# A change to a kernel

A Trainium2 kernel in Tile. Each change is traced through the code before it is run; then its result is given, and at the end why.

## The inputs

From the reference program:

~~~python
D_MODEL = 1024
BATCH = 1
SEQ = 1024
DEPTH = 1
MIX_A = D_MODEL // 2
MIX_B = D_MODEL - MIX_A
CHUNK = 128
A_GROUPS = 4
A_GROUP_DIM = MIX_A // A_GROUPS
B_HEAD_DIM = 64
B_HEADS = MIX_B // B_HEAD_DIM
LORA_W = 64
LORA_A = 64
LORA_G = 160
RWKV_COLS = 3 * MIX_B + LORA_W + LORA_A + LORA_G
IN_COLS = 2 * MIX_A + RWKV_COLS
FFN_HIDDEN = ((8 * D_MODEL + 3 * 256 - 1) // (3 * 256)) * 256
ALPHA = (2 * DEPTH) ** 0.25
BETA = (8 * DEPTH) ** -0.25
LN_EPS = 1e-5
GN_EPS = 64e-5
kernel_name = "hybrid_gmlp_rwkv7_deepnorm_adaln"
_drawn_inputs = setup_inputs
def setup_inputs(seed: int = 0) -> dict:
    key = jax.random.key(seed)
    ks = jax.random.split(key, 32)
    L, D = DEPTH, D_MODEL
    f32 = jnp.float32
    nrm = lambda k, shape, s: jax.random.normal(k, shape, f32) * s
    return {
        "x": nrm(ks[0], (BATCH, SEQ, D), 1.0),
        "c": nrm(ks[1], (BATCH, D), 1.0),
        "emb_ln_g": 1.0 + nrm(ks[2], (D,), 0.05),
        "emb_ln_b": nrm(ks[3], (D,), 0.02),
        "w_ada": nrm(ks[4], (L, D, 6 * D), 0.5 * D ** -0.5),
        "b_ada": nrm(ks[5], (L, 6 * D), 0.02),
        "w_in": nrm(ks[6], (L, D, IN_COLS), D ** -0.5),
        "mu_shift": jax.random.uniform(ks[7], (L, RWKV_COLS), f32),
        "sg_ln_g": 1.0 + nrm(ks[8], (L, MIX_A), 0.05),
        "sg_ln_b": nrm(ks[9], (L, MIX_A), 0.02),
        "w_s": nrm(ks[10], (L, A_GROUPS, CHUNK, CHUNK), CHUNK ** -0.5),
        "b_s": 1.0 + nrm(ks[11], (L, A_GROUPS, CHUNK), 0.1),
        "w0": jax.random.uniform(ks[12], (L, MIX_B), f32, -6.0, 1.0),
        "w_up": nrm(ks[13], (L, LORA_W, MIX_B), LORA_W ** -0.5),
        "a0": nrm(ks[14], (L, MIX_B), 0.1),
        "a_up": nrm(ks[15], (L, LORA_A, MIX_B), LORA_A ** -0.5),
        "g_up": nrm(ks[16], (L, LORA_G, MIX_B), LORA_G ** -0.5),
        "k_k": 0.85 + nrm(ks[17], (L, MIX_B), 0.05),
        "k_a": 1.0 + nrm(ks[18], (L, MIX_B), 0.05),
        "r_k": nrm(ks[19], (L, B_HEADS, B_HEAD_DIM), 0.1),
        "lnx_g": 1.0 + nrm(ks[20], (L, MIX_B), 0.05),
        "lnx_b": nrm(ks[21], (L, MIX_B), 0.02),
        "w_out": nrm(ks[22], (L, D, D), BETA * D ** -0.5),
        "ln1_g": 1.0 + nrm(ks[23], (L, D), 0.05),
        "ln1_b": nrm(ks[24], (L, D), 0.02),
        "w_ffn_in": nrm(ks[25], (L, D, 2 * FFN_HIDDEN), D ** -0.5),
        "w_ffn_out": nrm(ks[26], (L, FFN_HIDDEN, D), BETA * FFN_HIDDEN ** -0.5),
        "ln2_g": 1.0 + nrm(ks[27], (L, D), 0.05),
        "ln2_b": nrm(ks[28], (L, D), 0.02),
    }
def setup_inputs(seed=0):
    import zlib
    import numpy as np
    out = dict(_drawn_inputs(seed))
    spreads = {}
    factors = {'emb_ln_b': 2.949,
     'b_ada': 4.681,
     'sg_ln_g': 29.054,
     'sg_ln_b': 64.0,
     'b_s': 6.948,
     'w_up': 8.0,
     'a0': 8.0,
     'a_up': 2.76,
     'k_k': 61.137,
     'k_a': 8.0,
     'r_k': 3.532,
     'lnx_g': 28.231,
     'lnx_b': 64.0,
     'ln1_b': 2.848,
     'ln2_b': 2.741}
    for name, (base, spread) in spreads.items():
        noise = np.random.default_rng([zlib.crc32(name.encode()), seed]).standard_normal(out[name].shape)
        drawn = base * np.exp(spread * noise) if base else spread * noise
        out[name] = __import__('jax').numpy.asarray(drawn.astype(out[name].dtype))
    for name, factor in factors.items():
        out[name] = (out[name] * factor).astype(out[name].dtype)
    return out
~~~

## The kernel

This version passes the check below. Parts that the changes do not touch are left out, as marked.

~~~python
import math
from contextlib import ExitStack
import concourse.bass as bass
import concourse.tile as tile
from concourse import mybir
from concourse.masks import make_identity
from concourse._compat import with_exitstack
F32 = mybir.dt.float32
F32R = mybir.dt.float32r
F16 = mybir.dt.float16
AF = mybir.ActivationFunctionType
ALU = mybir.AluOpType
PSUM = bass.MemoryType.PSUM
DRAM = bass.MemoryType.DRAM
P = 128
S = 1024
D = 1024
NK = D // P
MIX = 512
FFN = 2816
NF = FFN // P
NH = NF // 2
# ... lines 23 to 28 left out
LAG = 24
# ... lines 30 to 35 left out
NZ = 7
MIXN = 3
FILLM = 6
WABUF = 4
XBUF = 14
NA = 1
NBB = 2
HRI = 1
WLV = (0,)
NM = 3
# ... lines 46 to 51 stand in the diff
GDEL = 7
TP2 = 7
TP3 = 8
E0 = 1
E1 = 2
E2 = 1
E3 = 1
EB = 0
H2V = (0, 1, 2, 3)
A1G = (0, 2)
# ... lines 62 to 70 left out
W4, W5 = 8, 4
# ... lines 72 to 74 left out
def kernel_body(ctx, tc, inp, out, dbg=None):
    nc = tc.nc
    dbg = dbg or {}
    V, A, G, T = nc.vector, nc.scalar, nc.gpsimd, nc.tensor
# ... lines 79 to 82 left out
    def f(ap):
        return ap.bitcast(F32)
    const = ctx.enter_context(tc.tile_pool(name="const", bufs=1))
    dram = ctx.enter_context(tc.tile_pool(name="dram", bufs=1, space=DRAM))
    wp = ctx.enter_context(tc.tile_pool(name="wp", bufs=5))
    psA = ctx.enter_context(tc.tile_pool(name="psA", bufs=3, space=PSUM))
    psR = ctx.enter_context(tc.tile_pool(name="psR", bufs=5, space=PSUM))
# ... lines 90 to 94 left out
    ca = actx.enter_context(tc.tile_pool(name="ca", bufs=1))
# ... lines 96 to 101 left out
    def cst(shape, name, pool=None, dt=F32):
        return (pool or const).tile(shape, dt, tag=name, name=name)
# ... lines 104 to 111 left out
    with tc.using_default_side("right"):
        hp = hctx.enter_context(tc.tile_pool(name="hp", bufs=1))
    hh = hp.tile([P, NK, S], F32R, tag="hh", name="hh")
    hl = hp.tile([P, NK, S], F32R, tag="hl", name="hl")
    ra = actx.enter_context(tc.tile_pool(name="ra", bufs=1))
    lora = ra.tile([P, S], F32, tag="lora", name="lora")
    wup = ra.tile([P, MIX], F32, tag="wup", name="wup")
    rkv = actx.enter_context(tc.tile_pool(name="rkv", bufs=NZ))
    sctx = ExitStack()
    st = sctx.enter_context(tc.tile_pool(name="st", bufs=1))
    xs = []
    for t in range(8):
# ... lines 124 to 126 left out
        xs.append(x)
# ... lines 128 to 137 left out
    vecs += [("g1", inp["ln1_g"][0]), ("b1", inp["ln1_b"][0]), ("mu", inp["mu_shift"][0][0:1792]),
# ... lines 139 to 142 left out
    for i, (n, ap) in enumerate(vecs):
        if len(ap.shape) == 2:
            r, w = ap.shape
            src = ap
        elif ap.shape[0] % P == 0:
            r, w = ap.shape[0] // P, P
            src = ap.rearrange("(r w) -> r w", w=w)
        else:
            r, w = 1, ap.shape[0]
            src = ap.rearrange("(r w) -> r w", w=w)
# ... lines 153 to 156 left out
        loads.append((stg[nrow:nrow + r, o:o + w], src))
# ... lines 158 to 165 left out
    s1c, b1c, s2c, b2c = (cst([P, NK], n) for n in ("s1c", "b1c", "s2c", "b2c"))
# ... lines 167 to 169 left out
    def ln_stats(pool, src, n, eps, rstd, nmean, tag):
        st = pool.tile([P, n // 512, 6], F32, tag=tag + "st", name=tag + "st")
        for i in range(n // 512):
            V.bn_stats(out=st[:, i, :], in_=src[:, i * 512:(i + 1) * 512])
        mv = pool.tile([P, 2], F32, tag=tag + "mv", name=tag + "mv")
        V.bn_aggr(out=mv, in_=st)
        ve = pool.tile([P, 1], F32, tag=tag + "ve", name=tag + "ve")
        V.tensor_scalar(out=ve, in0=mv[:, 1:2], scalar1=eps, scalar2=None, op0=ALU.add)
        i = G.tensor_tensor(out=rstd, in0=ve, in1=nhalf[:, 0:1], op=ALU.pow)
        return i, V.scalar_tensor_tensor(out=nmean, in0=mv[:, 0:1], scalar=-1.0, in1=rstd, op0=ALU.mult, op1=ALU.mult)
    def wload(src, n):
        wr = wp.tile([P, NK, n], F32, tag="w", name="wr")
        nc.sync.dma_start(wr, src.rearrange("(k p) n -> p k n", p=P))
        return wr
    def wsplit(wr, eng=V, alloc=None):
        shape = [int(s) for s in wr.shape]
        alloc = alloc or (lambda name: wp.tile(shape, F32R, tag="w", name=name))
        wh = alloc("wh")
        A.activation(wh, wr, AF.Copy)
        wl = alloc("wl")
        eng.tensor_tensor(out=wl, in0=wr, in1=f(wh), op=ALU.subtract)
        return wh, wl
    def mm_ws(w, xh, xl, m, alloc, name="mm", res=None):
        wh, wl = w
        res = [] if res is None else res
        for hf in range(2):
            cs = slice(hf * 512, hf * 512 + 512)
            ps = alloc(name)
            res.append(ps)
            for k in range(NK):
                T.matmul(ps[0:m, :], wh[:, k, 0:m], xh[:, k, cs], start=(k == 0), stop=False)
                T.matmul(ps[0:m, :], wh[:, k, 0:m], xl[:, k, cs], start=False, stop=False)
                T.matmul(ps[0:m, :], wl[:, k, 0:m], xh[:, k, cs], start=False, stop=(k == NK - 1))
# ... lines 203 to 212 left out
    def ada(b, pool):
        acc = pool.tile([P, 1024], F32, tag="acc", name="acc", bufs=2)
        for k in range(NK):
# ... lines 216 to 232 left out
        o = slice(4 * b, 4 * b + 4)
        V.scalar_tensor_tensor(out=s1c[:, o], in0=m[:, 1, :], scalar=1.0, in1=cl("eg", 4 * b, 4), op0=ALU.add, op1=ALU.mult)
        V.scalar_tensor_tensor(out=b1c[:, o], in0=m[:, 1, :], scalar=1.0, in1=cl("eb", 4 * b, 4), op0=ALU.add, op1=ALU.mult)
        V.tensor_tensor(out=b1c[:, o], in0=b1c[:, o], in1=m[:, 0, :], op=ALU.add)
    with sctx:
# ... lines 238 to 241 left out
        A.activation(csl, ct, AF.Tanh, scale=0.5)
        V.tensor_scalar(out=csl, in0=csl, scalar1=0.5, scalar2=0.5, op0=ALU.mult, op1=ALU.add)
        V.tensor_tensor(out=csl, in0=csl, in1=ct, op=ALU.mult)
        def hrs(hf):
# ... lines 246 to 249 left out
            for k in range(NK):
# ... lines 251 to 253 left out
                if k % 4:
                    A.activation(hr[hf][k // 2][:, k % 2, :], pt, AF.Copy)
# ... lines 256 to 259 left out
        inx = lambda name: st.tile([P, NK, P], F32R, tag="x", name=name, bufs=XBUF)
        mods = [ada(b, st) for b in range(2)]
        for k in range(NK):
            if k == 4:
                wfirst.append((wload(w_in[:, 2560:2688], P), P))
            next(mods[0])
            for dst, src in loads[0:NSML]:
                nc.sync.dma_start(dst, src)
# ... lines 268 to 278 left out
        wfirst.append((wload(w_in[:, 2688:2816], P), P))
        wr = wp.tile([P, NK, 96], F32, tag="w", name="wr")
        for i in range(3):
            nc.sync.dma_start(wr[:, :, 32 * i:32 * i + 32], w_in[:, 2816:2848].rearrange("(k p) n -> p k n", p=P))
        wfirst.append((wr, 96))
        wfirst = [(wsplit(w, V if i in WLV else G, None if i else inx), m) for i, (w, m) in enumerate(wfirst)]
        pfirst = [[None, None] for _ in range(3)]
        def some(i, hf, k0, k1):
# ... lines 287 to 289 left out
            cs, ps = slice(hf * 512, hf * 512 + 512), pfirst[i][hf][0:m, :]
            for k in range(k0, k1):
                T.matmul(ps, wh[:, k, 0:m], hh[:, k, cs], start=(k == 0), stop=False)
                T.matmul(ps, wh[:, k, 0:m], hl[:, k, cs], start=False, stop=False)
                T.matmul(ps, wl[:, k, 0:m], hh[:, k, cs], start=False, stop=(k == NK - 1))
        def makeh(b, hf, g=None, n0=0):
            for k in range(4 * b, 4 * b + 4):
                cs, hk = slice(hf * 512, hf * 512 + 512), hr[hf][k // 2][:, k % 2, :]
                A.activation(hh[:, k, cs], hk, AF.Identity, bias=b1c[:, k:k + 1], scale=s1c[:, k:k + 1])
                late = [G.tensor_scalar(out=hk, in0=hk, scalar1=s1c[:, k:k + 1], scalar2=b1c[:, k:k + 1],
                                        op0=ALU.mult, op1=ALU.add),
                        (G if k % 4 == HLG else V).tensor_tensor(out=hl[:, k, cs], in0=hk, in1=f(hh)[:, k, cs], op=ALU.subtract)]
                if g and k % 4 >= n0:
                    tc.keep_in_program_order(late[1])
                    next(g, None)
            return late
        drain(mods[0])
        makeh(0, 0, mods[1], NA)
        for i in range(4):
            if i == HRI:
                hrs(1)
                for _ in range(NM):
# ... lines 312 to 319 left out
        for hf in range(2):
            late = makeh(1, hf)
            for i in range(3):
                some(i, hf, 4, NK)
        G.tensor_scalar(out=omu, in0=cl("mu", 0, 15), scalar1=-1.0, scalar2=1.0, op0=ALU.mult, op1=ALU.add)
# ... lines 325 to 328 left out
        for i in late:
            masks.enter_context(tc.issue_after(i.ins if hasattr(i, 'ins') else i))
        with masks:
# ... lines 332 to 349 left out
            for h0 in (0, 64):
                hs = slice(h0, h0 + 64)
# ... lines 352 to 374 left out
            for e in range(2):
                G.tensor_copy(msk2[:, e, :], msk)
                pp = slice(64 * e, 64 * e + 64)
# ... lines 378 to 387 left out
        def sx(shape, name, dt=F32):
            return st.tile(shape, dt, tag="x", name=name, bufs=XBUF)
# ... lines 390 to 395 left out
        def shift(pp, z0, z1, m, mi):
            mu, om = cl("mu", mi), omu[:, mi:mi + 1]
            bd = rkv.tile([P, 1], F32, tag="bd", name="bd", bufs=2)
            A.activation(bd[0:m], pp[0][0:m, 511:512], AF.Copy, scale=mu[0:m])
            for ps, z in ((pp[0], z0), (pp[1], z1)):
                A.activation(z[0:m, :], ps[0:m, :], AF.Copy, scale=om[0:m])
# ... lines 402 to 411 left out
        for z, w in ((gda, S), (gua, MIX)):
            hi, lo = sx([P, w], "ghi", F32R), sx([P, w], "glo", F32R)
            A.activation(hi, z, AF.Copy)
            V.tensor_tensor(out=lo, in0=z, in1=f(hi), op=ALU.subtract)
            parts.append((hi, lo))
        for z, w, rs in ((gdb, S, slice(32, 64)), (gub, MIX, slice(64, 96))):
            r3 = sx([96, w], "gr3", F32R)
            A.activation(r3, z, AF.Copy)
            V.tensor_tensor(out=r3[rs], in0=z[rs], in1=f(r3)[rs], op=ALU.subtract)
            parts.append(r3)
        (gdh, gdl), (guh, gul), gd3, gu3 = parts
        for q in range(4):
            for hf in range(2):
                ts, qs = slice(hf * 512, hf * 512 + 512), slice(q * P, (q + 1) * P)
# ... lines 426 to 431 left out
                A.activation(go, pg, AF.Copy)
# ... lines 433 to 435 left out
        G.affine_select(out=wsr, in_=wsr, pattern=[[0, 4], [-1, P]], compare_op=ALU.is_ge, fill=0.0,
                        base=0, channel_multiplier=1)
# ... lines 438 to 452 left out
        V.tensor_scalar(out=cgd, in0=cgd, scalar1=0.5, scalar2=None, op0=ALU.mult)
# ... lines 454 to 457 left out
    rw = mctx.enter_context(tc.tile_pool(name="rw", bufs=1))
# ... lines 459 to 461 left out
    def rt(n, tag, name=None, shape=None, bufs=None, dt=F32):
        return rw.tile(shape or [P, n], dt, tag=tag, name=name or tag, bufs=bufs)
    def proj(q, res):
        for i, nm in enumerate("rkv"):
# ... lines 466 to 470 left out
            res.append((z0, z1))
# ... lines 472 to 474 left out
    def rwkv(q, hf, zr, zk, zv, carry):
        def rs(shape, tag, name=None, dt=F32, bufs=2):
            return rw.tile(shape, dt, tag=tag, name=name or tag, bufs=bufs)
        ts = slice(hf * 512, hf * 512 + 512)
        r, k, v = zr[hf], zk[hf], zv[hf]
        qs = slice(q * P, (q + 1) * P)
# ... lines 481 to 483 left out
        A.activation(sq, k, AF.Square, scale=cl("k_k", q))
        ps = pst("pw")
        T.matmul(ps, wup[0:64, qs], lora[0:64, ts], start=True, stop=True)
        u = rt(512, "t1", "u")
        A.activation(u, ps, AF.Tanh, bias=hw0[:, q:q + 1], scale=0.5)
        G.tensor_scalar(out=u, in0=u, scalar1=1.0, scalar2=None, op0=ALU.add)
        cg = rt(512, "t2", "cg")
        for i in (0, 256):
            V.tensor_tensor_scan(cg[:, i:i + 256], smask, u[:, i:i + 256], 0.0, ALU.mult, ALU.add)
        Pp = rt(0, "Pp", shape=[P, 8, C + 1])
# ... lines 494 to 496 left out
        A.activation(Pi, cg, AF.Exp, scale=0.5 * KAPPA)
        pC = rt(8, "pC", bufs=2)
        V.tensor_copy(pC, Pp[:, :, C])
        for _ in range(E0):
# ... lines 501 to 505 left out
        V.tensor_scalar(out=n8, in0=ps[:, 0:8], scalar1=1e-24, scalar2=None, op0=ALU.max)
        G.tensor_tensor(out=n8, in0=n8, in1=nhalf[:, 0:8], op=ALU.pow)
        nb = rt(0, "t3", "nb", shape=[P, 4, P])
        A.activation(nb.rearrange("p t (h j) -> p (t h) j", h=2), n8.unsqueeze(2).to_broadcast([P, 8, C]), AF.Copy)
# ... lines 510 to 512 left out
        A.activation(a2, ps, AF.Tanh, bias=ha0[:, q:q + 1], scale=0.5)
        for _ in range(E1):
# ... lines 515 to 519 left out
        G.tensor_scalar(out=a3, in0=a2, scalar1=0.5, scalar2=0.5, op0=ALU.mult, op1=ALU.add)
        kn = rt(512, "t2", "kn")
        V.scalar_tensor_tensor(out=kn, in0=k, scalar=cl("k_k", q), in1=ps, op0=ALU.mult, op1=ALU.mult)
        yield
        AR = rs([P, 2, 8, C], "AR")
        V.scalar_tensor_tensor(out=AR[:, 0, :, :], in0=c8(kn), scalar=-1.0, in1=Pp[:, :, 0:C],
                               op0=ALU.mult, op1=ALU.mult)
        V.tensor_tensor(out=AR[:, 1, :, :], in0=c8(r), in1=Pp[:, :, 1:C + 1], op=ALU.mult)
        BK = rt(0, "BK", shape=[P, 4, 4, C])
        Bv, Kv = BK[:, :, 0:4:3, :], BK[:, :, 1:3, :]
        V.tensor_tensor(out=kn, in0=kn, in1=Pi, op=ALU.mult)
        V.tensor_tensor(out=Bv, in0=c42(kn), in1=c42(a3), op=ALU.mult)
        yield
        G.tensor_scalar(out=a2, in0=a2, scalar1=hka[:, q:q + 1], scalar2=oka[:, q:q + 1], op0=ALU.mult, op1=ALU.add)
        kf = rt(512, "t1", "kf")
        G.tensor_tensor(out=kf, in0=k, in1=a2, op=ALU.mult)
        V.tensor_tensor(out=Kv, in0=c42(kf), in1=c42(Pi), op=ALU.mult)
        rk = rt(512, "t2", "rk")
        V.scalar_tensor_tensor(out=rk, in0=r, scalar=cl("r_k", q), in1=kf, op0=ALU.mult, op1=ALU.mult)
# ... lines 539 to 547 left out
        AW = rt(0, "AW", shape=[P, 4, 2, P])
        SB = rs([P, 4, 2, 2, 3 * C], "SB")
        UV = rs([P, 4, 2, 2, C], "UV")
        half = [(slice(0, 64), slice(64, 128)), (slice(64, 128), slice(0, 64))]
# ... lines 552 to 571 left out
        for tp in range(2):
# ... lines 573 to 577 left out
            A.activation(SB[:, 2 * tp:2 * tp + 2, :, :, P:P + C].rearrange("p t e h j -> p (t e) h j"),
                         ps.rearrange("p (t h j) -> p t h j", t=4, h=2), AF.Copy)
# ... lines 580 to 587 left out
        for e in range(2):
            kp = half[e][1]
            A.activation(UV[kp, :, e, :, :], ps[kp, :].rearrange("p (t h j) -> p t h j", t=4, h=2), AF.Copy)
        yield
        def each(fn):
            for t in range(4):
                for h in range(2):
                    for p in range(2):
                        fn(slice(p * 64, p * 64 + 64), t, h)
# ... lines 597 to 609 left out
        for e, (pp, _) in enumerate(half):
            A.activation(T1[pp, :, :, e * C:e * C + C], SB[pp, :, e, :, 0:C], AF.Copy)
        for e, (pp, _) in enumerate(half):
            V.tensor_tensor(out=T2[pp, :, :, e * C:e * C + C], in0=SB[pp, :, e, :, 0:C],
                            in1=T1[pp, :, :, e * C:e * C + C], op=ALU.subtract)
# ... lines 615 to 623 left out
        V.tensor_tensor(out=v8(Y), in0=ps.rearrange("p (x j) -> p x j", j=C), in1=bc(lm[1], 8, C), op=ALU.mult)
        G.tensor_tensor(out=v8(Y), in0=v8(Y), in1=bc(i16, 8, C), op=ALU.add)
        Z = v16("Z")
        for e, (pp, _) in enumerate(half):
            G.tensor_tensor(out=Z[pp], in0=T1[pp, :, :, e * C:e * C + C],
                            in1=lmT[pp].unsqueeze(1).unsqueeze(1).to_broadcast([C, 4, 2, C]), op=ALU.mult)
        G.tensor_tensor(out=v8(Z), in0=v8(Z), in1=bc(i16, 8, C), op=ALU.add)
# ... lines 631 to 647 left out
        G.tensor_tensor(out=v8(Ym), in0=v8(Y), in1=bc(i16, 8, C), op=ALU.subtract)
# ... lines 649 to 656 left out
        V.scalar_tensor_tensor(out=v8(E), in0=v8(Ym), scalar=-TS, in1=ps.rearrange("p (x j) -> p x j", j=C),
                               op0=ALU.mult, op1=ALU.add)
# ... lines 659 to 662 left out
        A.activation(W, ps4(ps), AF.Copy, scale=1.0 / TS)
# ... lines 664 to 672 left out
        V.scalar_tensor_tensor(out=v8(Z), in0=ps2.rearrange("p (x j) -> p x j", j=C), scalar=1.0 / TS, in1=v8(Z16),
                               op0=ALU.mult, op1=ALU.add)
# ... lines 675 to 681 left out
        A.activation(AW[:, :, :, C:P], o, AF.Copy)
        yield
        AU = rt(0, "AU", shape=[P, 4, 2, C])
        for tp in range(2):
            ps = pst("au")
            p4 = ps.rearrange("p (t h w) -> p t h w", t=2, h=2)
            ts2 = slice(2 * tp, 2 * tp + 2)
            for t in range(2):
                for h in range(2):
                    for pp, _ in half:
                        T.matmul(p4[pp, t, h, :], Z[pp, 2 * tp + t, h, :], AW[pp, 2 * tp + t, h, :], start=True, stop=True)
            A.activation(AU[:, ts2, :, :], p4[:, :, :, 0:C], AF.Copy)
            for e, (pp, _) in enumerate(half):
# ... lines 695 to 702 left out
        for e, (pp, _) in enumerate(half):
# ... lines 704 to 718 left out
        for _ in hstep(ps, lambda t, e, h: SB[:, t, e, h, P:P + C], lambda t, e, h: UV[:, t, e, h, :]):
            pass
        V.tensor_tensor(out=Hc.rearrange("p t e j -> p (t e) j"), in0=c64(ps),
                        in1=pC.unsqueeze(2).to_broadcast([P, 8, C]), op=ALU.mult)
# ... lines 723 to 726 left out
        ST = rt(0, "ST", shape=[P, 9, C])
# ... lines 728 to 732 left out
        for c in range(8):
# ... lines 734 to 738 left out
            for h in range(2):
                hs = slice(h * 64, h * 64 + 64)
# ... lines 741 to 746 left out
        ysb = rt(512, "t1", "ysb")
        A.activation(ysb, yp, AF.Copy)
        yq = pst("ys")
# ... lines 750 to 752 left out
        for c in range(first, 8):
            for h in range(2):
                hs = slice(h * 64, h * 64 + 64)
                T.matmul(oy[hs, c, :], ST[hs, c, :], RH[hs, c, :], start=True, stop=True)
        V.tensor_tensor(out=ysb, in0=ysb, in1=yq, op=ALU.add)
        sq = rt(512, "t3", "ysq")
        A.activation(sq, ysb, AF.Square)
        for _ in range(E2):
# ... lines 761 to 766 left out
        V.tensor_scalar(out=g8, in0=ps[:, 0:8], scalar1=GN_EPS, scalar2=None, op0=ALU.add)
        G.tensor_tensor(out=g8, in0=g8, in1=nhalf[:, 0:8], op=ALU.pow)
        nb = rt(0, "t3", "nb", shape=[P, 4, P])
        A.activation(nb.rearrange("p t (h j) -> p (t h) j", h=2), g8.unsqueeze(2).to_broadcast([P, 8, C]), AF.Copy)
        for _ in range(E3):
# ... lines 772 to 775 left out
        V.scalar_tensor_tensor(out=ysb, in0=ysb, scalar=cl("lxg", q), in1=ps, op0=ALU.mult, op1=ALU.mult)
        V.scalar_tensor_tensor(out=ysb, in0=ysb, scalar=cl("lxb", q), in1=bn, op0=ALU.add, op1=ALU.add)
        V.tensor_tensor(out=ysb, in0=ysb, in1=gg, op=ALU.mult)
# ... lines 779 to 781 left out
        A.activation(s, ps, AF.Square, scale=GELU_B)
        V.scalar_tensor_tensor(out=s, in0=s, scalar=1.0, in1=ps, op0=ALU.add, op1=ALU.mult)
        A.activation(s, s, AF.Tanh, scale=GELU_A)
        V.scalar_tensor_tensor(out=dst, in0=s, scalar=1.0, in1=ps, op0=ALU.add, op1=ALU.mult)
    def projg(c0):
        res = []
        pp = yield from mm_ws(wsplit(wload(w_in[:, c0:c0 + P], P)), hh, hl, P, pmm)
        for ps in pp:
            z = gm.tile([P, 512], F32, tag="gz", name="gz", bufs=2)
            gelu2(ps, z)
            res.append(z)
        return res
    def late(c0, tail, side=iter(())):
        run = None
        for g in range(4):
            gen, i, zz = projg(c0 + g * P), 0, None
            while True:
                try:
                    w = next(gen)
                except StopIteration as e:
                    zz = e.value
                    break
                yield w
                i += 1
                if g == 3 and i >= SD0 and i % 2 == 0:
                    w = next(side, None)
                    if w:
                        yield w
                if run and i >= GDEL and next(run, None) is not None:
                    yield 1
            if run:
                yield from run
            run = tail(g, zz)
        yield from run
    def gmlp_v():
        def tail(g, zz):
            for tp in range(2):
# ... lines 819 to 822 left out
                A.activation(vs, ps.rearrange("p (t d) -> p t d", t=4), AF.Copy)
# ... lines 824 to 827 left out
        yield from late(512, tail)
        for t in range(8):
            V.bn_aggr(out=vmv[:, t, :], in_=vst[:, t, :, :])
        V.tensor_scalar(out=vrs, in0=vmv[:, :, 1], scalar1=4.0 * LN_EPS, scalar2=None, op0=ALU.add)
        G.tensor_tensor(out=vrs, in0=vrs, in1=nhalf[:, 0:8], op=ALU.pow)
        V.scalar_tensor_tensor(out=vnm, in0=vmv[:, :, 0], scalar=-1.0, in1=vrs, op0=ALU.mult, op1=ALU.mult)
    def gmlp_u():
        def tail(g, zz):
            ws = gm.tile([P, 2, P], F32, tag="ws", name="ws")
            nc.sync.dma_start(ws, w_dram[:, g, :, :])
            for tp in range(2):
# ... lines 839 to 844 left out
                ps = pst("sg")
# ... lines 846 to 854 left out
        yield from late(0, tail, out_a())
    def modrest():
        for j in range(16, 48, 2):
            acc = gm.tile([P, 256], F32, tag="acc", name="acc")
            for k in range(0, NK, 4):
# ... lines 860 to 872 left out
        V.scalar_tensor_tensor(out=s2c, in0=modc[:, 32:40], scalar=1.0, in1=cl("g1", 0, 8), op0=ALU.add, op1=ALU.mult)
        V.scalar_tensor_tensor(out=b2c, in0=modc[:, 32:40], scalar=1.0, in1=cl("b1", 0, 8), op0=ALU.add, op1=ALU.mult)
        V.tensor_tensor(out=b2c, in0=b2c, in1=modc[:, 24:32], op=ALU.add)
# ... lines 876 to 885 left out
    def out_w(k):
        if not gt1:
            gt1.append(wp.tile([P, D], F32, tag="w", name="gt1"))
# ... lines 889 to 891 left out
        V.tensor_tensor(out=wr, in0=wr, in1=gt1[0], op=ALU.mult)
        w2 = wr.rearrange("p (n w) -> p n w", n=2)
        A.activation(outk(hh, k), w2, AF.Copy)
        V.tensor_tensor(out=outk(hl, k), in0=w2, in1=f(outk(hh, k)), op=ALU.subtract)
    def out_a():
# ... lines 897 to 899 left out
        m0.append(mixout(0))
        next(m0[0])
    def out_b():
        for i, k in enumerate(KO[4:]):
            out_w(k)
            yield OY
            for _ in range(MB[i]):
                yield next(m0[0])
    def mixout(t, wide=None):
        tsl = slice(t * P, (t + 1) * P)
        src = y_dram[:, tsl].rearrange("(k p) t -> p k t", p=P)
        if wide:
            yh, yl, raw = wide
            ya, yr = raw[:, 0:4, :], raw[:, 4:8, :]
        elif t > 3:
            yh, yl = (bl[0].tile([P, NK, P], F32R, tag=n, name=n) for n in ("yh", "yl"))
            ya, yr = (bl[0].tile([P, 4, P], F32, tag="yr", name="yr") for _ in range(2))
        else:
            ya, yr = (rkv.tile([P, 4, P], F32, tag="z", name="yr") for _ in range(2))
            yh, yl = ([rkv.tile([P, 4, P], F32R, tag="z", name=n) for _ in range(2)] for n in ("yh", "yl"))
        def rows(y, k0, k1):
            return y[:, k0:k1, :] if t > 3 else y[k0 // 4][:, k0 % 4:(k1 - 1) % 4 + 1, :]
        def part(k0, k1, yr):
            nc.sync.dma_start(yr, src[:, k0:k1, :])
            A.activation(rows(yh, k0, k1), yr, AF.Copy)
            V.tensor_tensor(out=rows(yl, k0, k1), in0=yr, in1=f(rows(yh, k0, k1)), op=ALU.subtract)
        if t:
            part(0, 4, ya)
        else:
            part(0, 3, ya[:, 0:3, :])
        part(4, NK - 1, yr[:, 0:3, :])
# ... lines 931 to 933 left out
        for n, i in [(n, i) for kr in ((0, 4), (4, 6), (6, 7), (7, 8)) for n in range(2) for i in range(*kr)]:
            k = KO[i]
            if k == 3 and n == 0 and t == 0:
                part(3, 4, ya[:, 3:4, :])
            if k == NK - 1 and n == 0:
                part(NK - 1, NK, yr[:, 3:4, :])
# ... lines 940 to 944 left out
            T.matmul(ps, rows(yl, k, k + 1)[:, 0, :], outk(hh, k)[:, n, :], start=False, stop=(k == NK - 1))
# ... lines 946 to 953 left out
    def skip(t, x, ag, ab, second):
        nc.sync.dma_start(x, inp["x"][0, t * P:(t + 1) * P, :])
        tc.keep_in_program_order(A.activation(x, x, AF.Identity, bias=nma[:, t:t + 1], scale=rsa[:, t:t + 1]))
        for n, e in ((0, G), (1, second)):
            ns = slice(n * 512, n * 512 + 512)
            tc.keep_in_program_order(e.tensor_tensor(out=x[:, ns], in0=x[:, ns], in1=ag[:, ns], op=ALU.mult))
            e.tensor_tensor(out=x[:, ns], in0=x[:, ns], in1=ab[:, ns], op=ALU.add)
    def norm1(pool, t, x, sk, mo):
        for n in range(2):
            ns = slice(n * 512, n * 512 + 512)
# ... lines 964 to 966 left out
        A.activation(x, x, AF.Identity, bias=rr[:, 1:2], scale=rr[:, 0:1])
        nc.sync.dma_start(x1_dram[t * P:(t + 1) * P, :], x)
    def mixfirst():
# ... lines 970 to 976 left out
        nxt = m0[0]
        for t in range(4):
# ... lines 979 to 981 left out
            cur = nxt
            for _ in range(MP if t else 2):
# ... lines 984 to 987 left out
            if t < 3:
                nxt = mixout(t + 1)
                next(nxt)
            pss = yield from cur
            norm1(rw, t, r, sk[t], pss)
            early.append(r)
# ... lines 994 to 996 left out
        with tc.using_default_side("right"):
            bl.append(wctx.enter_context(tc.tile_pool(name="bl", bufs=1)))
        m4.append(mixout(4))
        for _ in range(2 * NK - 2):
            yield next(m4[0])
    def mix(a, b, n):
        i = 0
        for w in a:
            yield w
            i += 1
            if i % n == 0:
                w = next(b, None)
                if w is not None:
# ... lines 1010 to 1014 left out
    z = [[] for _ in range(4)]
    carry = [rt(C, "carry", f"carry{q}", bufs=2) for q in range(4)]
    batch = lambda b: rwkv(b // 2, b % 2, *z[b // 2], carry[b // 2])
    class Fill:
# ... lines 1019 to 1028 left out
        def rest(self):
            while self.gens:
                drain(self.gens.pop(0))
            self.got = 0
# ... lines 1033 to 1040 left out
    gm = gmx.enter_context(tc.tile_pool(name="gm", bufs=1))
# ... lines 1042 to 1046 left out
    live, nxt, age, rnd = [], 0, LAG, 0
    started = 0
    while live or nxt < 8:
        if nxt < 8 and len(live) < 2 and (not live or age >= (LAGL if nxt == 7 else LAG)):
            if nxt % 2 == 0 and nxt:
                pj.rest()
            live.append(batch(nxt))
            nxt += 1
            age = 0
        if nxt % 2 == 1 and nxt < 7 and age == PJ0:
            pj = Fill(proj(nxt // 2 + 1, z[nxt // 2 + 1]))
        done = nxt == 8 and not pj.gens and not fill.gens
# ... lines 1059 to 1061 left out
        if nxt == 8 and len(live) == 1 and started < 2:
            pj.rest()
            fill.rest()
            if not started:
                fill = Fill(out_b())
                fill.rest()
            started = 2
            fill = Fill(mixfirst())
        live = [g for g in live if step(g)]
        age += 1
        rnd += 1
        busy = bool(pj.gens)
        pj.give(FILLP)
        fill.give(FILLM if started == 2 else FILL3 if nxt >= 7 else FILL if busy else FILL2)
    fill.rest()
    mctx.close()
    actx.close()
    dump("y", y_dram); dump("modc", modc)
    fctx = ExitStack()
# ... lines 1081 to 1086 stand in the diff
    pinned = []
    def pin(ins):
# ... lines 1089 to 1096 stand in the diff
        return t
    w_fi = inp["w_ffn_in"][0]
    w_fo = inp["w_ffn_out"][0]
    O1, O2, O3, O4, O22, OS1, OS2 = 0, 4, 0, 4, 8, 12, 16
    order = [kk + NH * i for kk in range(NH) for i in range(2)]
    QA11, QA12, QS1, QS2, QA22, QS3, QS4 = range(7)
    class Col:
# ... lines 1104 to 1110 stand in the diff
            return wload(w_fi[:, o + self.m * P:o + (self.m + 1) * P], P)
        def prod(self, ps, w, h, l, o, more=False):
            for k in range(4):
                ks = slice(k * P, (k + 1) * P)
                T.matmul(ps, w[:, 0, ks], h[:, o + k, :], start=k == 0 and not more, stop=False, skip_group_check=more)
                T.matmul(ps, w[:, 0, ks], l[:, o + k, :], start=False, stop=False, skip_group_check=more)
                T.matmul(ps, w[:, 1, ks], h[:, o + k, :], start=False, stop=k == 3, skip_group_check=more)
            return ps
        def first(self):
            self.started = True
            self.p1 = self.prod(pmm("p1"), self.w1 or comb(self.g0, "wc"), a1h, a1l, O1)
        def first_out(self):
# ... lines 1123 to 1128 stand in the diff
            pin(V.tensor_tensor(out=self.sg, in0=self.p2, in1=self.s1, op=ALU.add))
            pin(A.activation(self.sg, self.sg, AF.Silu))
        def sums(self):
            wu = self.wu or self.load(FFN)
            self.u0, self.u1 = wu[:, 0:4, :], wu[:, 4:8, :]
            self.t1 = tsum(self.u0, self.g0)
# ... lines 1135 to 1166 stand in the diff
                nxt.sums()
            self.prod(b, w3, a2h, a2l, O4, True)
            add(u4, e, u4)
            if nxt and not nxt.started:
                nxt.split1()
            self.prod(e, w4n, a2h, a2l, O22, True)
            add(s1, b, s1)
            pin(G.tensor_tensor(out=s1, in0=s1, in1=self.sg, op=ALU.mult))
            self.f0 = s1
            if nxt:
                nxt.split6()
            add(u2, e, u2)
            pin(A.activation(u2, u2, AF.Silu))
            pin(G.tensor_tensor(out=u4, in0=u4, in1=u2, op=ALU.mult))
            self.f1 = u4
# ... lines 1182 to 1189 stand in the diff
        next(m5)
        rowload(ag, "emb_ln_g")
# ... lines 1192 to 1200 stand in the diff
                for k in range(4):
                    T.transpose(pt[:, k * P:(k + 1) * P], x[:, (4 * kh + k) * P:(4 * kh + k + 1) * P], ident)
                for k in range(4):
                    kk = 4 * kh + k
                    if kh and t in H2V:
                        V.tensor_scalar(out=r[:, kk, :], in0=pt[:, k * P:(k + 1) * P], scalar1=s2c[:, kk:kk + 1],
                                        scalar2=b2c[:, kk:kk + 1], op0=ALU.mult, op1=ALU.add)
                    else:
                        A.activation(r[:, kk, :], pt[:, k * P:(k + 1) * P], AF.Identity, bias=b2c[:, kk:kk + 1],
                                     scale=s2c[:, kk:kk + 1])
            if t < 4:
                tsl = slice(t * P, (t + 1) * P)
                A.activation(a1h[:, :, tsl], r, AF.Copy)
                (G if t in A1G else V).tensor_tensor(out=a1l[:, :, tsl], in0=r, in1=f(a1h)[:, :, tsl], op=ALU.subtract)
# ... lines 1215 to 1222 stand in the diff
        nxt, feats = m4[0], 0
        for t in range(4):
            cur, nxt = nxt, (mixout(t + 5, ys[t // 2] if t % 2 == 0 else None) if t else m5) if t < 3 else None
            skip(t + 4, xs[t], ag, ab, V)
            for _ in range(2):
                if t:
                    steps(cur, 5)
                if feats < 2 * t and feats < t + 3:
                    feat(feats, early[feats] if feats < 4 else xs[feats - 4])
                    feats += 1
            pss = drain(cur)
            if t and nxt:
                next(nxt)
            norm1(bp, t + 4, xs[t], xs[t], pss)
        cs = [Col(m) for m in order[0:NCOL]]
        for c in cs[0:2]:
            c.first()
        for t in range(feats, 8):
            if t == TP2:
                cs[0].second()
            if t == TP3:
                cs[1].second(pst)
# ... lines 1245 to 1247 left out
    dump("x1", x1_dram)
    with tc.using_default_side("right"):
        aq = fi.enter_context(tc.tile_pool(name="aq", bufs=1))
    a2h, a2l = (aq.tile([P, 20, 512], F32R, tag=n, name=n) for n in ("a2h", "a2l"))
    ft = fi.enter_context(tc.tile_pool(name="ft", bufs=1))
    def tmp(name):
        return ft.tile([P, 512], F32, tag="tmp", name=name, bufs=8)
    def tsum(a, b):
        t = ft.tile([P, 4, P], F32, tag="ts", name="ts", bufs=4)
        pin(G.tensor_tensor(out=t, in0=a, in1=b, op=ALU.subtract))
# ... lines 1258 to 1285 stand in the diff
        pin(A.activation(t[:, 0, :], src, AF.Copy))
# ... lines 1287 to 1300 stand in the diff
        yield
        sub(lo.f0, lo.f0, lo.f1)
        yield
        put(QS3, kk, lo.f0)
    def upper(kk, lo, c):
        put(QA12, kk, c.f0)
        put(QA22, kk, c.f1)
        yield
        pin(V.tensor_tensor(out=lo.f1, in0=lo.f1, in1=c.f1, op=ALU.add))
        put(QS1, kk, lo.f1)
        sub(c.f1, c.f1, lo.f0)
        put(QS2, kk, c.f1)
# ... lines 1313 to 1333 stand in the diff
            lo = c
            tails.append(lower(m % NH, lo))
        else:
            tails.append(upper(m % NH, lo, c))
    while tails:
        hook()
    pinned.clear()
    fr, wr = (wp.tile([P, 2, 512], F32, tag="w", name=n) for n in ("fr", "wr"))
    nc.scalar.dma_start(fr, q_dram[QA11][0].rearrange("k p n -> p k n"))
    nc.scalar.dma_start(wr, w_fo[0:2 * P, 0:512].rearrange("(k p) n -> p k n", p=P))
    ahead = [(split2(wp, "w", fr[:, i, :], "fs"), split2(wp, "w", wr[:, i, :], "ws")) for i in range(2)]
    fi.close()
    with ExitStack() as octx:
        ob = octx.enter_context(tc.tile_pool(name="ob", bufs=1))
        B11 = ob.tile([P, NH, 512], F32, tag="b11", name="b11")
        ring = octx.enter_context(tc.tile_pool(name="ring", bufs=6))
        op = octx.enter_context(tc.tile_pool(name="op", bufs=1))
        B12, B21, B22 = (op.tile([P, NH, 512], F32, tag=n, name=n) for n in ("b12", "b21", "b22"))
        half = lambda n: slice(n * 512, n * 512 + 512)
# ... lines 1353 to 1361 left out
        def product(q, w, pss, more=False, pre=None, tail=0, done=None, every=2, ahead=(), dq=nc.sync):
            last = []
            def mm(t, kk, fs, ws):
                ts = slice(t * P, (t + 1) * P)
# ... lines 1366 to 1369 left out
            for kk in range(NH):
# ... lines 1371 to 1377 left out
                else:
# ... lines 1379 to 1381 left out
                    else:
# ... lines 1383 to 1387 left out
                        fs = split2(ring, "s", fr[:, kk - k0, :], "fs")
                    if kk == NH - tail:
                        wt = ob.tile([P, 5, 2, 512], F32R, tag="b11", name="wt")
                    ws = split2(ring, "s", w[:, kk, :], "ws", wt[:, kk - NH + tail] if kk >= NH - tail else None)
                if kk >= NH - tail:
                    last.append((kk, fs, ws))
# ... lines 1394 to 1401 left out
            for t in range(4):
                for x in last:
                    mm(t, *x)
                if not tail:
                    pending.append((1 + every * t, done(t, pss[t])))
# ... lines 1407 to 1413 left out
        def add(e, o, a, b, op=ALU.add):
            tc.keep_in_program_order(e.tensor_tensor(out=o, in0=a, in1=b, op=op))
        def norm2(t):
# ... lines 1417 to 1425 left out
            if t == 7:
                for n in range(2):
                    V.scalar_tensor_tensor(out=r2[:, half(n)], in0=r2[:, half(n)], scalar=mv[:, 0:1], in1=lg[:, half(n)],
                                           op0=ALU.subtract, op1=ALU.mult)
            else:
                G.tensor_tensor(out=nm, in0=nm, in1=rr, op=ALU.mult)
                for _ in range(NWAIT):
# ... lines 1433 to 1446 left out
        def rows(*l):
            for dst, src in l:
                nc.sync.dma_start(dst, src.unsqueeze(0).to_broadcast([P, D]))
        wfo(B11, 0, 0, 2, 4, nc.scalar)
        diff = lambda o, a, b, k: add(V, o[:, k, :], a[:, k, :], b[:, k, :], ALU.subtract)
        s1 = stile("s1")
# ... lines 1453 to 1457 left out
        def gated(t, n, src, out=None):
            out = temp() if out is None else out
            add(V, out, src, gt2[:, half(n)], ALU.mult)
            yield
            add(V, R[t][:, half(n)], R[t][:, half(n)], out)
        def copied(dst):
            def done(t, ps):
                A.activation(dst[:, t, :], ps, AF.Copy)
# ... lines 1466 to 1490 left out
        product(QA11, B11, psa, pre=pre1, ahead=ahead, dq=nc.scalar, done=copied(s1))
        def pre5(k):
            diff(B11, B12, B11, k)
            chunks(k, B21, 1, 0)
            if k == 3:
                A.activation(gab, gab, AF.Copy, scale=ALPHA)
            if k > 3 and k % 2 == 0:
                pending.append((0, skip2(k // 2 - 2)))
        product(QS1, B11, psb, pre=pre5, done=copied(s5))
        def pre2(k):
            if k in (0, 2, 4):
                wfo(B22, 1, 1, 2 * k, min(2 * k + 4, NH))
            if k < 8 and k % 2 == 0:
                pending.append((0, skip2(4 + k // 2)))
# ... lines 1505 to 1513 left out
        def done6(t, ps):
            u = u4[:, t, :]
            add(V, u, ps, s1[:, t, :])
            yield
            x = s5[:, t, :]
            add(V, x, u, x, ALU.subtract)
# ... lines 1520 to 1542 left out
        def done3(t, ps):
            u = s1[:, t, :]
# ... lines 1545 to 1564 left out
def kernel(**inputs):
# ... lines 1566 to 1572 left out
    for name in _INS:
        a = _np.ascontiguousarray(inputs[name])
        arrays[f"in_{name}_dram"] = a
        args[name] = nc.dram_tensor(f"in_{name}_dram", a.shape, _mybir.dt.from_np(a.dtype), kind="ExternalInput").ap()
    outs = []
    for i, (shape, dtype) in enumerate(_OUTS):
        dt = _mybir.dt.from_np(_np.dtype(dtype))
        outs.append(nc.dram_tensor(f"out_{i}_dram", shape, dt, kind="ExternalOutput").ap())
# ... lines 1581 to 1584 left out
~~~

## The check

Each version is built for the chip and then run in the instruction-level simulator with its race detector on. The run must end, and the outputs must be finite and agree with the reference within bounds. A version can fail by a data race, a semaphore race, a deadlock, NaN or inf, wrong values, a read of memory that it has not written, or a refusal by the build. The simulator fills memory that was never written with NaN and refuses most reads of bytes that still belong to an earlier tile. Tile gives a tile its slot at its first write; tiles of one tag take their slots in the order in which the code first writes them, while other ready work may be reordered; a deadlock over slots is found when the kernel is built. The race detector takes semaphore waits and drains, with what follows from them, as order. Queue order serves between TensorE's matmuls and transposes, except in the row-tile case below; on another engine it does not order a compute instruction's write after an earlier compute instruction's read, whatever the distance. It also counts as data races, when nothing orders them, two engines on one PSUM bank and 32-partition quadrant, reads included; two matmuls from different row tiles of one tiling mode into one bank and quadrant; and two Pool instructions in which different Q7 cores both read or both write the same 16 partitions, the cores being counted from each operand's start partition. A wait on an engine's compute instruction covers its earlier compute instructions. Most reads of SBUF or PSUM bytes last written under another tensor's name are refused, padding included.

## Change 1, to the kernel above

~~~diff
--- before.py
+++ after.py
@@ -46,6 +46,7 @@
 NSML = 3
 HLG = 9
 NCOL = 3
+NEARLY = 4
 NWAIT = 6
 RLATE = 10
 MODC = 0.5
@@ -1081,6 +1082,7 @@
     fi = ExitStack()
     ap = fi.enter_context(tc.tile_pool(name="ap", bufs=1))
     w4 = fi.enter_context(tc.tile_pool(name="w4", bufs=W4))
+    w5 = fi.enter_context(tc.tile_pool(name="w5", bufs=W5))
     a1h, a1l = (ap.tile([P, NK, 512], F32R, tag=n, name=n) for n in ("a1h", "a1l"))
     q_dram = [[dram.tile([min(2, NH - k), P, 1024 if j in PAIRS else 512], F32, name=f"q{j}_{k}")
                for k in range(0, NH, 2)] for j in range(7)]
@@ -1089,8 +1091,8 @@
         return tc.keep_in_program_order(ins) if pinned else ins
     def pair4(name):
         return w4.tile([P, 2, 512], F32R, tag="w4", name=name)
-    def comb(src, name):
-        t = pair4(name)
+    def comb(src, name, t=None):
+        t = pair4(name) if t is None else t
         v = [t[:, i, :].rearrange("p (k n) -> p k n", n=P) for i in range(2)]
         pin(A.activation(v[0], src, AF.Copy))
         pin(V.tensor_tensor(out=v[1], in0=src, in1=f(v[0]), op=ALU.subtract))
@@ -1104,7 +1106,7 @@
         def __init__(self, m):
             self.m = m
             self.sg = self.w1 = None
-            self.started, self.wu = False, None
+            self.started, self.wu, self.both = False, None, False
             wg = self.load(0)
             self.g0, self.g1 = wg[:, 0:4, :], wg[:, 4:8, :]
         def load(self, o):
@@ -1123,6 +1125,10 @@
             self.s1 = tmp("s1")
             pin(A.activation(self.s1, self.p1, AF.Copy))
         def second(self, alloc=pmm):
+            self.both = alloc is None
+            if self.both:
+                self.prod(self.p1, comb(self.g1, "wc"), a1h, a1l, O2, True)
+                return
             self.p2 = self.prod(alloc("p2"), comb(self.g1, "wc"), a1h, a1l, O2)
         def second_out(self):
             self.sg = tmp("sg")
@@ -1135,32 +1141,39 @@
             self.t2 = tsum(self.u1, self.t1)
         def split1(self):
             self.w1 = comb(self.g0, "wc")
-        def split6(self):
-            self.w6 = comb(self.t2, "wc")
-        def rest(self, start, nxt, hook):
+        def split6(self, pool=None):
+            self.pool = pool
+            self.w6 = comb(self.t2, "wc", self.other())
+        def other(self):
+            return self.pool.tile([P, 2, 512], F32R, tag="w5", name="wc") if self.pool else None
+        def rest(self, start, nxt, hook, late=False):
             add = lambda o, a, b: pin(V.tensor_tensor(out=o, in0=a, in1=b, op=ALU.add))
-            w2 = None if self.sg else comb(self.g1, "wc")
+            w2 = None if self.sg or self.both else comb(self.g1, "wc")
             b = self.prod(pst("pb"), self.w6, a2h, a2l, OS2)
             start()
             s1 = self.s1
-            w5 = comb(self.t1, "wc")
+            u2 = tmp("u2")
+            add(u2, b, s1)
+            w5 = comb(self.t1, "wc", self.other())
+            if late:
+                hook()
             t3 = tsum(self.u1, self.u0)
-            u2 = tmp("u2")
             if w2 is not None:
                 self.prod(self.p1, w2, a1h, a1l, O2, True)
-            add(u2, b, s1)
-            hook()
             w7 = comb(t3, "wc")
             t4 = tsum(self.g1, self.t2)
-            hook()
+            if late:
+                hook()
             self.prod(b, w5, a2h, a2l, OS1, True)
-            if w2 is not None:
+            if self.sg is None:
                 self.sg = tmp("sg")
                 pin(A.activation(self.sg, self.p1, AF.Silu))
             w3 = comb(self.u1, "wc")
             e = self.prod(pst("pe"), w7, a2h, a2l, O3)
             u4 = tmp("u4")
             add(u4, b, s1)
+            if not late:
+                hook()
             w4n = comb(t4, "wc")
             hook()
             if nxt:
@@ -1182,8 +1195,8 @@
     with ExitStack() as bctx:
         bp = bctx.enter_context(tc.tile_pool(name="bp", bufs=2))
         xs = [bp.tile([P, D], F32, tag="x", name="xb", bufs=4) for t in range(4)]
-        ys = [[w4.tile([P, NK, P], dt, tag=n, name="yw", bufs=b) for dt in (F32R, F32R, F32)]
-              for n, b in (("w4", W4), ("w5", W5))]
+        ys = [[p.tile([P, NK, P], dt, tag=n, name="yw") for dt in (F32R, F32R, F32)]
+              for p, n in ((w4, "w4"), (w5, "w5"))]
         ag, ab = (bp.tile([P, D], F32, tag=n, name=n, bufs=1) for n in ("ag", "ab"))
         next(m4[0])
         m5 = mixout(5, ys[0])
@@ -1192,9 +1205,12 @@
         rowload(ab, "emb_ln_b")
         V.tensor_scalar(out=ab, in0=ab, scalar1=ALPHA, scalar2=None, op0=ALU.mult)
         raw = []
+        def s1sum(j):
+            r = raw[j + 4]
+            pin(G.tensor_tensor(out=r[:, 0:4, :], in0=r[:, 0:4, :], in1=r[:, 4:8, :], op=ALU.add))
         def feat(t, x):
-            n, b = ("w4", W4) if t < 6 else ("w5", W5)
-            r = w4.tile([P, NK, P], F32, tag=n, name="h2r", bufs=b)
+            p, n = (w4, "w4") if t < 6 else (w5, "w5")
+            r = p.tile([P, NK, P], F32, tag=n, name="h2r")
             raw.append(r)
             for kh in range(2):
                 pt = pst("pt2")
@@ -1215,8 +1231,8 @@
                 return
             r0 = raw[t - 4]
             V.tensor_tensor(out=r0[:, 0:4, :], in0=r0[:, 0:4, :], in1=r[:, 0:4, :], op=ALU.subtract)
-            V.tensor_tensor(out=r0[:, 4:8, :], in0=r0[:, 4:8, :], in1=r0[:, 0:4, :], op=ALU.add)
-            V.tensor_tensor(out=r0[:, 4:8, :], in0=r0[:, 4:8, :], in1=r[:, 4:8, :], op=ALU.subtract)
+            if t < 7:
+                s1sum(t - 4)
         def steps(g, n):
             for _ in range(n):
                 next(g)
@@ -1258,28 +1274,31 @@
         return t
     for c in cs[0:2]:
         c.first_out()
+    pinned.append(1)
+    cs[0].sums()
+    s1sum(3)
+    def part(j, o, src):
+        sl = slice(j * P, (j + 1) * P)
+        pin(A.activation(a2h[:, o:o + 4, sl], src, AF.Copy))
+        pin(V.tensor_tensor(out=a2l[:, o:o + 4, sl], in0=src, in1=f(a2h)[:, o:o + 4, sl], op=ALU.subtract))
+    for j in range(4):
+        r0, r1 = raw[j], raw[j + 4]
+        s2 = tmp("s2").rearrange("p (k n) -> p k n", n=P)
+        pin(V.tensor_tensor(out=s2, in0=r1[:, 4:8, :], in1=r0[:, 0:4, :], op=ALU.subtract))
+        part(j, 16, s2)
+        pin(V.tensor_tensor(out=r0[:, 4:8, :], in0=r0[:, 4:8, :], in1=s2, op=ALU.subtract))
     cs[0].second_out()
     if TP3 > 7:
         cs[1].second(pst)
     cs[1].second_out()
+    cs.append(Col(order[3]))
     for c in cs[2:]:
         c.first()
         c.first_out()
-        c.second()
-        c.second_out()
-    for j in range(4):
-        sl = slice(j * P, (j + 1) * P)
-        r0, r1 = raw[j], raw[j + 4]
-        def part(o, src):
-            n = int(src.shape[1])
-            pin(A.activation(a2h[:, o:o + n, sl], src, AF.Copy))
-            pin(V.tensor_tensor(out=a2l[:, o:o + n, sl], in0=src, in1=f(a2h)[:, o:o + n, sl], op=ALU.subtract))
-        pin(G.tensor_tensor(out=r1[:, 0:4, :], in0=r1[:, 0:4, :], in1=r1[:, 4:8, :], op=ALU.add))
-        part(8, r1[:, 4:8, :])
-        part(12, r1[:, 0:4, :])
-        pin(G.tensor_tensor(out=r1[:, 4:8, :], in0=r1[:, 4:8, :], in1=r0[:, 0:4, :], op=ALU.subtract))
-        part(0, r0)
-        part(16, r1[:, 4:8, :])
+        c.second(None)
+        if c is cs[2]:
+            for j in range(4):
+                part(j, 12, raw[j + 4][:, 0:4, :])
     def split2(pool, tag, src, name, t=None):
         if t is None:
             t = pool.tile([P, 2, 512], F32R, tag=tag, name=name)
@@ -1287,14 +1306,20 @@
         pin(V.tensor_tensor(out=t[:, 1, :], in0=src, in1=f(t[:, 0, :]), op=ALU.subtract))
         return t
     sub = lambda o, a, b: pin(V.tensor_tensor(out=o, in0=a, in1=b, op=ALU.subtract))
-    cs += [None] * (len(order) - NCOL)
-    tails = []
+    cs += [None] * (len(order) - NEARLY)
+    def late():
+        for o, src in ((0, lambda j: raw[j][:, 0:4, :]), (4, lambda j: raw[j][:, 4:8, :]),
+                       (8, lambda j: raw[j + 4][:, 4:8, :])):
+            for j in range(4):
+                part(j, o, src(j))
+            yield
+    tails = [late()]
     def hook():
         if tails and next(tails[0], True):
             tails.pop(0)
     def put(j, kk, t):
         if j in PAIRS:
-            t = f(split2(w4, "w5", t, "qp", w4.tile([P, 2, 512], F32R, tag="w5", name="qp", bufs=W5))).rearrange("p i n -> p (i n)")
+            t = f(split2(w5, "w5", t, "qp")).rearrange("p i n -> p (i n)")
         nc.sync.dma_start(q_dram[j][kk // 2][kk % 2], t)
     def lower(kk, lo):
         put(QA11, kk, lo.f0)
@@ -1313,21 +1338,20 @@
         yield
         sub(c.f0, c.f0, c.f1)
         put(QS4, kk, c.f0)
-    pinned.append(1)
-    cs[0].sums()
-    cs[0].split6()
+    cs[0].split6(w5)
     for i, m in enumerate(order):
         c = cs[i]
         if i + 1 < len(order) and cs[i + 1] is None:
             cs[i + 1] = Col(order[i + 1])
             cs[i + 1].wu = cs[i + 1].load(FFN)
         def start(c=c, i=i):
-            if i >= NCOL:
+            if i >= NEARLY:
                 c.first_out()
-            hook()
-        if i >= NCOL:
+            if i:
+                hook()
+        if i >= NEARLY:
             c.first()
-        c.rest(start, cs[i + 1] if i + 1 < len(order) else None, hook)
+        c.rest(start, cs[i + 1] if i + 1 < len(order) else None, hook, i == 0)
         while tails:
             hook()
         if i % 2 == 0:
~~~

### Trace

1. The diff by hunk.
 - `NEARLY = 4` is added.
 - Tag `w5` moves from pool `w4` into its own pool `w5`, 4 bufs.
 - `comb` may take a given tile.
 - `Col.second(None)` accumulates the second product into `p1` and leaves `sg` unset, with `both` set.
 - `split6` and `other` let `w6` and `w5` come from pool `w5`.
 - `rest` allocates `u2` earlier, moves the hooks, and takes Silu from `p1` when `sg is None`.
 - `s1sum` moves to `feat`, on Pool. `S2` goes into a `tmp` tile.
 - A fourth early column `cs[3]` is appended, and its `first_out` writes an early `tmp`.
 - `late()` becomes the first tail and writes `a2h`/`a2l` at 0, 4 and 8.
 - `start` runs a hook only for `i > 0`.

2. Algebra of the features. With A11, A12 in `raw[j]` and A21, A22 in `raw[j+4]`, `feat` leaves S3 = A11-A21 in `r0[:, 0:4]`, and `s1sum` leaves S1 = A21+A22 in `r[:, 0:4]` after that subtraction has read A21. `s2 = r1[4:8] - r0[0:4]` is A22-A11+A21 = S2, and `r0[4:8] - s2` is S4. The old code reached the same five blocks. `s1sum(3)` precedes `part(3, 12, ...)`. The values close.

3. Is each part of `a2h` written before column 0 reads it? `w6` reads offset 16, written in the `s2` loop. `w5` reads 12, written after `cs[2]`. The first late hook writes 0 before `w7` uses O3. The second writes 4 before `w3` uses O4. The hook after `w4n` writes 8 before `w4n` uses O22. All precede their reads in program order, and Tile tracks the dependency.

4. Slots of `w4` and `w5`. In `w4`, `raw[0..5]` hold 6 of 8 slots, so combs rotate through 2 until late offset 4 frees `raw[0..3]`. Before that point only `w7` is taken in `rest(0)`; `w3` comes after the second hook. In `w5`, `raw[6]` and `raw[7]` hold 2, and `w6` and `w5` of column 0 take the other 2. `PAIRS` puts begin only with `lower`, after `late` is drained by `while tails`. No cycle appears here.

5. PSUM. `p1` of columns 2 and 3 stays live through their `second(None)` and later Silu. The main group there restarts with `start=k == 0 and not more`, so the added product accumulates. `first_out` copies `p1` between the two products, which Tile orders. Any left-out lines in `pmm` do not alter this: `b` and `e` come from `pst`. Hardware allows reading a partial sum when synchronised, as the PSUM page of the Trainium skill states, and here the product of `first` has already ended with `stop` at `k == 3`.

6. The `tmp` tag has `bufs=8`, and the diff leaves that line alone. Does the fourth early column still fit? Before `rest(0)`:
 - `first_out` of columns 0 to 3 gives four `s1`.
 - `second_out` of columns 0 and 1 gives two `sg`.
 - The four `s2` are released after their `part` and subtraction.
 Six stay live. `rest(0)` adds `u2` and `u4`, making 8. It ends by releasing `sg` and `u2` of column 0, while `s1` becomes `f0` and `u4` becomes `f1`.

7. Trip i = 1. Live at entry: `f0`, `f1` of column 0; `s1`, `sg` of column 1; `s1` of columns 2 and 3. That is 6. `u2` and `u4` make 8 and use the slots freed by column 0. `lower` works in place on `lo.f0`. After the trip, `sg` and `u2` of column 1 go free, and `upper` for columns 0 and 1 is appended.

8. Trip i = 2. Live at entry: `f0`, `f1` of column 0; `f0`, `f1` of column 1; `s1` of column 2; `s1` of column 3. That is 6. Column 2 has `both` true and `sg` None.
 - `start()` runs one hook, since `i` is 2. `upper` does `put(QA12, kk, c.f0)` and `put(QA22, kk, c.f1)` and yields. Column 1's tiles are still needed by later steps, and column 0's by the next.
 - `u2 = tmp("u2")`, written by `add(u2, b, s1)`: 7 live.
 - `late` is False, so the two `if late: hook()` lines do nothing.
 - `if self.sg is None: self.sg = tmp("sg")`, written by Silu: 8 live.
 - `u4 = tmp("u4")`, written by `add(u4, b, s1)`: the ninth.

9. Can any of the eight go free before `u4` is written?
 - `lo.f1` is next touched by `op=ALU.add` into `lo.f1` and `put(QS1, ...)`, and `lo.f0` by `sub(c.f1, c.f1, lo.f0)`, all in `upper`'s second step. That step runs in the hook under `if not late`, which stands after `add(u4, b, s1)`.
 - `c.f1` and `c.f0` of column 1 are read there or later.
 - `s1` of column 2 is read by `add(u4, b, s1)` itself and by later lines.
 - `s1` of column 3 waits for trip 3.
 - `u2` is next read by `add(u2, e, u2)`, and `sg` by the Pool multiply, both later.
 Every release lies behind the `u4` write.

10. Could the scheduler pull the hook's work forward? `pinned` holds an entry from before `cs[0].sums()` until `pinned.clear()` after the loop, so `pin` returns `tc.keep_in_program_order(ins)`. `add(u4, ...)` and the `lo.f1` addition and `sub(c.f1, ...)` are all pinned VectorE instructions, with `add(u4, ...)` first. They cannot pass it, and it cannot get a slot.

11. Check against the old count. There the early columns were 3, so trip 2 had 4 tail tiles plus `s1` and `sg` of column 2, then `u2` and `u4`: 8, which fits. A later trip such as i = 4 has 4 tail tiles, `s1`, `u2`, `sg` and `u4`: again 8. The extra one in the new trip 2 is column 3's early `s1`, while column 2's `sg` is still to be allocated. The count therefore agrees with the constant of the passing code.

12. Forecast: the values, `w4`/`w5` rotation and PSUM use close, but the ninth `tmp` of trip 2 waits for releases pinned behind it on the same engine. This holds on every schedule and is met at build time, before any race or value could show: a slot deadlock.

Verdict before the run: it deadlocks (chance of passing: 6 in 100).

### Result

The version deadlocked.

~~~text
DeadlockException: Deadlock detected!
Tile u4_9215 (needed by I-9216, InstTensorTensor from kernel.py::1150) is waiting for a slot of tag 'tmp' of pool 'ft' (bufs=8); all of that tag's slots are held by s1_8799, s1_8801, s1_8870, s1_8911, sg_9197, u2_9173, u4_9000, u4_9106.
Tile wr_9380 (needed by I-9381, InstDMACopy from kernel.py::183) is waiting for a slot of tag 'w' of pool 'wp' (bufs=5); all of that tag's slots are held by wr_8852, wr_9229, wr_9268, wr_9270, wr_9378.
If the tiles on a line above must be live at the same time, raise bufs= for their tag or give some of them another tag.
  line 1605, in kernel: with _tile.TileContext(nc) as tc:
~~~

## Trying a fix

Steps 8 to 10 found it: `u4_9215` of trip 2 is the ninth `tmp`; `s1_8799`, `s1_8801`, `u4_9000` and `u4_9106` are the tail tiles. The `wr_9380` line follows from it. Running the `upper` step before `u4` frees column 0's two without more SBUF.

~~~diff
--- before.py
+++ after.py
@@ -1171,8 +1171,8 @@
             w3 = comb(self.u1, "wc")
             e = self.prod(pst("pe"), w7, a2h, a2l, O3)
+            if not late:
+                hook()
             u4 = tmp("u4")
             add(u4, b, s1)
-            if not late:
-                hook()
             w4n = comb(t4, "wc")
             hook()
~~~

In trip 2 the second `upper` step now precedes `add(u4, b, s1)` and ends the uses of `lo.f0` and `lo.f1`. Six tiles stay, and `u4` is the seventh. Trip 4 still reaches eight at `sg`... before its hook only seven are live, so it fits too. Trip 0 is unchanged. A fault in the later, not yet built part remains the main risk. Chance of passing: 85 in 100.

The patched version passed the check.

The pass confirms that the peak of trip 2 was the fault: `sg` is still the eighth tile, but `u4` comes after the release. The patched version was not run on a chip. The patch cures the deadlock; from trip 1 on, one tail step now goes ahead of the `u4` write. By the same count of `tmp` tiles, a second hook in `start` would also release column 0's pair in time. "Trip 4 still reaches eight" is false: its peak is seven.

## Why change 1 failed

A `tmp` tile gets its slot at its first write, so a first write that finds all slots held must not be pinned ahead of every instruction that can release one. The rule comes from the message and from `tc.keep_in_program_order`. Before the change, unconditional hooks between `add(u2, b, s1)` and `add(u4, b, s1)` released tail tiles in time, and no early column 3 held one.

On a chip. The build stops while the instructions are being ordered, so no program exists and nothing reaches a chip.

The trace in hindsight. The forecast was right, and by the true cause. Steps 8 to 10 decided it.

Step 11 is false twice about the old kernel. "trip 2 had 4 tail tiles plus `s1` and `sg` of column 2, then `u2` and `u4`: 8": the old hook after `add(u2, b, s1)` frees `lo.f0` and `lo.f1` first and the next hook, which ends `upper`, frees column 1's pair, so the peak is 7 and `u4` makes 4. "i = 4 ... again 8": `s1` makes 5 and `u2` 6, the next two hooks free all four tail tiles, then `sg` and `u4` bring it back to 4. That step also overlooked the moved hook as a cause.

Step 5 leans on the left-out lines of `pmm`. The patched version's pass settles the checker's view of the value, `w4`/`w5` and PSUM doubts in steps 2 to 5.

To carry over. When a change starts a column earlier or moves a hook inside a pinned sequence, recount the live tiles of each tag at every first write, and check whether the instruction that releases a slot is pinned before or after that write.
